# A change to a kernel

A Trainium2 kernel in raw Bass. Each change is traced through the code before it is run; then its result is given, and at the end why.

## The inputs

From the reference program:

~~~python
D_MODEL = 1024
BATCH = 1
SEQ = 1024
DEPTH = 2
CTX_LEN = 256
GRID_W = 64
F32 = jnp.float32
GLA_HEADS = 4
GLA_DK = 64
GLA_DV = 64
GLA_GATE_RANK = 16
GLA_GATE_NORM = 16.0
GLA_CHUNK = 64
DIFF_HEADS = 4
DIFF_DH = 32
DIFF_DV = 2 * DIFF_DH
SWA_HEADS = 8
SWA_KV_HEADS = 2
SWA_Q_PER_KV = SWA_HEADS // SWA_KV_HEADS
SWA_DH = 64
WINDOW = 128
BLOCK = 128
ROPE_BASE = 10000.0
GLA_QK_W = GLA_HEADS * GLA_DK
GLA_V_W = GLA_HEADS * GLA_DV
DIFF_QK_W = DIFF_HEADS * 2 * DIFF_DH
DIFF_V_W = DIFF_HEADS * DIFF_DV
SWA_Q_W = SWA_HEADS * SWA_DH
SWA_KV_W = SWA_KV_HEADS * SWA_DH
IN_SPLITS = (GLA_QK_W, GLA_QK_W, GLA_V_W, GLA_V_W, GLA_GATE_RANK, GLA_GATE_RANK,
             DIFF_QK_W, DIFF_QK_W, DIFF_V_W, SWA_Q_W, SWA_KV_W, SWA_KV_W)
IN_WIDTH = 2 * GLA_QK_W + 2 * GLA_V_W + 2 * GLA_GATE_RANK + 2 * DIFF_QK_W + DIFF_V_W + SWA_Q_W + 2 * SWA_KV_W
MIX_WIDTH = GLA_V_W + DIFF_V_W + SWA_Q_W
FFN_HIDDEN = ((8 * D_MODEL // 3 + 255) // 256) * 256
def setup_inputs(seed: int = 0) -> dict:
    key = jax.random.key(seed)
    ks = jax.random.split(key, 20)
    D = D_MODEL
    def nrm(k, shape, s):
        return jax.random.normal(k, shape, F32) * s
    return {
        'x': nrm(ks[0], (BATCH, SEQ, D), 1.0),
        'c': nrm(ks[1], (BATCH, D), 1.0),
        'ctx': nrm(ks[2], (BATCH, CTX_LEN, D), 1.0),
        'c_ctx': nrm(ks[3], (D,), 1.0),
        'w_ada': nrm(ks[4], (DEPTH, D, 6 * D), 0.5 * D ** -0.5),
        'b_ada': nrm(ks[5], (DEPTH, 6 * D), 0.02),
        'w_in': nrm(ks[6], (DEPTH, D, IN_WIDTH), D ** -0.5),
        'w_gla_gate': nrm(ks[7], (DEPTH, 2, GLA_GATE_RANK, GLA_QK_W), GLA_GATE_RANK ** -0.5),
        'b_gla_gate': nrm(ks[8], (DEPTH, 2, GLA_QK_W), 0.1),
        'gla_norm_g': 1.0 + nrm(ks[9], (DEPTH, GLA_DV), 0.02),
        'diff_lambda': nrm(ks[10], (DEPTH, 4, DIFF_DH), 0.1),
        'diff_norm_g': 1.0 + nrm(ks[11], (DEPTH, DIFF_DV), 0.02),
        'swa_sink': nrm(ks[12], (DEPTH, SWA_HEADS), 0.5),
        'w_out': nrm(ks[13], (DEPTH, MIX_WIDTH, D), MIX_WIDTH ** -0.5 * DN_BETA),
        'ln_g': 1.0 + nrm(ks[14], (DEPTH, 2, D), 0.02),
        'ln_b': nrm(ks[15], (DEPTH, 2, D), 0.02),
        'w_ffn_gate': nrm(ks[16], (DEPTH, D, FFN_HIDDEN), D ** -0.5),
        'w_ffn_up': nrm(ks[17], (DEPTH, D, FFN_HIDDEN), D ** -0.5),
        'w_ffn_down': nrm(ks[18], (DEPTH, FFN_HIDDEN, D), FFN_HIDDEN ** -0.5 * DN_BETA),
    }
def setup_inputs(seed=0):
    import zlib
    import numpy as np
    out = dict(_drawn_inputs(seed))
    spreads = {}
    factors = {'ctx': 5.035,
     'b_ada': 4.993,
     'w_gla_gate': 7.588,
     'b_gla_gate': 8.0,
     'gla_norm_g': 51.24,
     'diff_lambda': 8.0,
     'diff_norm_g': 44.266,
     'swa_sink': 200.0}
    for name, (base, spread) in spreads.items():
        noise = np.random.default_rng([zlib.crc32(name.encode()), seed]).standard_normal(out[name].shape)
        drawn = base * np.exp(spread * noise) if base else spread * noise
        out[name] = __import__('jax').numpy.asarray(drawn.astype(out[name].dtype))
    for name, factor in factors.items():
        out[name] = (out[name] * factor).astype(out[name].dtype)
    return out
~~~

## The kernel

This version passes the check below. Parts that the changes do not touch are left out, as marked.

~~~python
import math
from contextlib import ExitStack
import concourse.bass as bass
import concourse.mybir as mybir
F32 = mybir.dt.float32
F32R = mybir.dt.float32r
I32 = mybir.dt.int32
ALU = mybir.AluOpType
ACT = mybir.ActivationFunctionType
AX = mybir.AxisListType
P = 128
LAYERS = 2
D = 1024
KT = D // P
N_CTX, N_LAT = 256, 1024
T = N_CTX + N_LAT
CTX_TILES, LAT_TILES = N_CTX // P, N_LAT // P
TILES = CTX_TILES + LAT_TILES
BANK = 512
# ... lines 20 to 23 left out
FFN_GROUPS = FFN_TILES // 2
LATE_TILES = list(range(TILES - 4, TILES))
# ... lines 26 to 29 left out
IN_TILES = 15
# ... lines 31 to 41 left out
NCH = T // CH
LEVELS = [64, 32, 16, 8, 4, 2, 1]
DIFF_HEADS, DIFF_DH = 4, 32
EARLY_HEADS = 3
SWA_HEADS, SWA_Q_PER_KV, SWA_DH = 8, 4, 64
SWA_KEYS = N_CTX + 3 * P
Q_RING = 4
EPS = 1e-6
ALPHA = (2.0 * LAYERS) ** 0.25
def peeled(eng, first, end, body):
    body(first, True)
    if end - first > 1:
        with eng.Fori(first + 1, end) as i:
            body(i, False)
def wait_apart(eng, sem, value, passed):
    eng.wait_ge(sem, value)
    eng.sem_inc(passed, 1)
def wait_count(eng, sem, value):
    if not isinstance(value, int) or value > 0:
        eng.wait_ge(sem, value)
class Live:
    def __init__(self, r, units, before):
        self.r, self.units, self.before = r, units, before
# ... lines 65 to 71 stand in the diff
            step(i, r, Live(r, units, (i - first) * units))
    if end > first + inline:
# ... lines 74 to 81 stand in the diff
    def ps(name, shape):
        return ctx.enter_context(nc.psum_tensor(name, shape, F32))
    def sem(name):
        return nc.alloc_semaphore(phase + name)
    return sb, ps, sem
def product(pe, out, st_hi, st_lo, mv_hi, mv_lo, start, stop):
    pe.matmul(out, st_hi, mv_hi, start=start, stop=False)
# ... lines 89 to 91 left out
    sb, _, sem = allocators(nc, ctx, f"in_w{layer}_")
    nm = f"in_w{layer}_"
# ... lines 94 to 101 left out
    sb, _, sem = allocators(nc, ctx, f"ring{layer}_")
# ... lines 103 to 109 left out
def first_norm(nc, t, res):
    with nc.cleanup_on_exit(), ExitStack() as ctx:
        sb, ps, sem = allocators(nc, ctx, "first_")
        uhi, ulo, ident, silu_c, weights = res["uhi"], res["ulo"], res["ident"], res["silu_c"], res["in_weights"]
        MOD_CHUNKS = 4
        WR = 3
        TURNS = 3
        GROUPS = [range(0, 4), range(4, 8), range(8, TILES)]
        units = [(g, kp) for g in range(len(GROUPS)) for kp in range(KT // 2)]
# ... lines 119 to 121 left out
        W = sb("first_ada_w", [P, WR, KT, BANK])
        B = sb("first_ada_b", [P, MOD_CHUNKS, P])
        R = sb("first_rows", [P, MOD_CHUNKS, P])
        mods = sb("first_mods", [P, MOD_CHUNKS, 4, 2])
        h = sb("first_h", [P, TILES, D])
        stats = sb("first_stats", [P, TILES, 2, 6])
        mv = sb("first_mv", [P, TILES, 2])
        sd = sb("first_sd", [P, TILES])
        rstd = sb("first_rstd", [P, TILES])
        nmu = sb("first_nmu", [P, TILES])
        eps = sb("first_eps", [P, 1])
        TR = ps("first_tr", [P, TURNS, 2, BANK])
# ... lines 134 to 137 left out
        h_in = [sem(f"h_in{i}") for i in range(TILES)]
        product_done, row_done, rows_turned, mods_done = sem("product_done"), sem("row_done"), sem("rows_turned"), sem("mods_done")
        st_done, mv_done, sd_done, rs_done, nm_done = sem("st_done"), sem("mv_done"), sem("sd_done"), sem("rs_done"), sem("nm_done")
        normed, turned, u_done, hi_done, lo_pool, lo_dve = (
            sem("normed"), sem("turned"), sem("u_done"), sem("hi_done"), sem("lo_pool"), sem("lo_dve"))
# ... lines 143 to 147 left out
        def columns(u):
            tiles = GROUPS[units[u][0]]
            return slice(tiles[0] * P, (tiles[-1] + 1) * P)
        def parts(u):
            return slice(2 * units[u][1], 2 * units[u][1] + 2)
        def modulated(u):
            first = 2 * (u % 4)
            return W[:, 1 + u // 4 % 2, first:first + 2, 0:len(GROUPS[units[u][0]]) * P]
        def factor(which, k, stream):
            return mods[:, 2 * which + k // 4, k % 4, 1 - stream:2 - stream]
        @block.sync
        def _(sp):
            def load_tile(i):
                src = t["ctx"][i * P:(i + 1) * P, :] if i < CTX_TILES else t["x"][(i - CTX_TILES) * P:(i - CTX_TILES + 1) * P, :]
                sp.dma_start(h[:, i, :], src).then_inc(h_in[i], 16)
            def load_chunk(c):
# ... lines 164 to 166 left out
                for j in range(4):
                    part = slice(c * BANK + j * P, c * BANK + (j + 1) * P)
# ... lines 169 to 197 left out
        def _(pe):
# ... lines 199 to 211 left out
            def turn(u):
                g, kp = units[u]
                pe.wait_ge(normed, GROUPS[g][-1] + 1)
                if u >= TURNS:
                    pe.wait_ge(u_done, u - TURNS + 1)
                for kk in range(2):
                    for a, i in enumerate(GROUPS[g]):
                        mm = pe.transpose(TR[:, u % TURNS, kk, a * P:(a + 1) * P], h[:, i, (2 * kp + kk) * P:(2 * kp + kk + 1) * P], ident[:, :])
                mm.then_inc(turned, 1)
# ... lines 221 to 295 left out
def norm_tiles(nc, t, res, kind, layer, tiles, last):
    with nc.cleanup_on_exit(), ExitStack() as ctx:
        sb, ps, sem = allocators(nc, ctx, f"norm_{kind}{layer}_")
        nm = f"norm_{kind}{layer}_"
# ... lines 300 to 306 left out
        first_pair, end_pair = tiles[0] // 2, tiles[-1] // 2 + 1
# ... lines 308 to 311 left out
        uhi, ulo, ident = res["uhi"], res["ulo"], res["ident"]
# ... lines 313 to 330 left out
        TR = ps(nm + "tr", [P, 2, KT, P])
# ... lines 332 to 349 left out
        st_done, mv_done, sd_done, rs_done, nm_done, normed = (
            [sem(n + str(j)) for j in range(2)] for n in ("st_done", "mv_done", "sd_done", "rs_done", "nm_done", "normed"))
        centered, h_done = sem("centered"), sem("h_done")
        turned, u_done, u_hi, u_lo = sem("turned"), sem("u_done"), sem("u_hi"), sem("u_lo")
# ... lines 354 to 382 left out
        def stagger(eng, step):
            back = SPLIT if modulated else NEXT
            staggered(eng, first_pair, end_pair, 2, back, step, inline=end_pair - first_pair)
# ... lines 386 to 493 left out
            def inverse(i, u, j):
                s = u % 2
                dve.wait_ge(sd_done[j], count(i, u))
                dve.reciprocal(rstd[:, s, j:j + 1], sd[:, s, j:j + 1]).then_inc(rs_done[j], 1)
                dve.wait_ge(rs_done[j], count(i, u))
# ... lines 499 to 605 left out
            def step(i, r, live):
                if attn and live(0) and not first_tile(i, r):
                    s = r % 2
                    pool.wait_ge(mix_hi, count(i, r))
                    pool.tensor_tensor(mlo[:, s, :, :], mix[:, :, :], mhi[:, s, :, :].bitcast(F32), ALU.subtract).then_inc(mix_lo, 1)
                if modulated and live(SPLIT) and not late(i, r - SPLIT):
                    u, s = r - SPLIT, (r - SPLIT) % 2
                    at = bass.ds(i * 2 * P + u * P, P)
                    pool.wait_ge(u_hi, count(i, u))
                    pool.tensor_tensor(ulo[:, :, at], x[:, s, :].rearrange("p (k n) -> p k n", k=KT), uhi[:, :, at].bitcast(F32), ALU.subtract).then_inc(u_lo, 1)
# ... lines 616 to 621 left out
        sb, ps, sem = allocators(nc, ctx, f"in{layer}_")
        nm = f"in{layer}_"
        uhi, ulo, ident = res["uhi"], res["ulo"], res["ident"]
# ... lines 625 to 663 left out
        units = [0, 1, "A", "B"] + list(range(2, IN_TILES))
        LAST = IN_TILES - 1
# ... lines 666 to 979 left out
    nm = f"outproj{layer}_"
# ... lines 981 to 1000 left out
    nm = f"head{layer}_"
# ... lines 1002 to 1012 left out
    for part, dst in enumerate((ghi, glo)):
        sp.dma_start(dst.bitcast(F32), t["gates"][part, :, h, :, :]).then_inc(done, 16)
def load_keys_and_queries(sp, t, h, kq, done):
    for rows, a, b in ((slice(0, 64), T_GK, T_GQ), (slice(64, P), T_GQ, T_GK)):
# ... lines 1017 to 1024 left out
    sb, _, sem = allocators(nc, ctx, f"early{layer}_")
    nm = f"early{layer}_"
# ... lines 1027 to 1040 left out
    rows = slice(HEAD_DK + 64 * h, HEAD_DK + 64 * h + 64)
    for j, part in enumerate((0, 1, 0)):
        sp.dma_start(dst[32 * j:32 * j + 32, :, :].bitcast(F32), t["heads"][part, rows, 0:T].rearrange("(a p) n -> p a n", p=32)).then_inc(done, 16)
def load_differential_queries(sp, t, dst, column, done):
    for j, part in enumerate((0, 0, 1)):
# ... lines 1046 to 1049 left out
        sb, ps, sem = allocators(nc, ctx, f"gla{layer}_")
        nm = f"gla{layer}_"
        ident = res["ident"]
        H, STEPS, RING = 4, 5, 3
# ... lines 1054 to 1058 left out
        NA, t0 = NCH - C0, C0 * P
        head = res["head"][layer]
        square = head["lv"]
# ... lines 1062 to 1065 left out
        E = sb(nm + "E", [P, 2, 2, T])
# ... lines 1067 to 1071 left out
        V = sb(nm + "V", [P, NCH, 2 * P])
        KT_ = sb(nm + "KeT", [P, NCH, P])
        S = sb(nm + "S", [P, 2, NCH, HALF])
# ... lines 1075 to 1080 left out
        block_mean = sb(nm + "block_mean", [P, P])
        eps = sb(nm + "eps", [P, 1])
        sd = sb(nm + "sd", [P, 2, 2 * NCH])
        rs = sb(nm + "rs", [P, 2, 2 * NCH])
# ... lines 1085 to 1121 left out
        for name, engine in ((("output", H - 1), "act"), (("mean", 1), "act"), (("root", 1), "dve")):
            plan(name, engine, 1)
        at = {name: n for n, name in enumerate(order)}
# ... lines 1125 to 1314 left out
            def mean(i):
                s = slot(("mean", i))
                pe.wait_ge(squared, i + 1)
                pe.wait_ge(load["bm"], 16)
                for c in ASKED:
                    mm = pe.matmul(U[:, s, 2 * c:2 * c + 2], square[:, chunk(c)], block_mean[:, 0:P:HALF], start=True, stop=True)
                mm.then_inc(unit_done, 1)
            def root(i):
                s = slot(("root", i))
                pe.wait_ge(rs_done, i + 1)
                for c in ASKED:
                    for half, rows in enumerate((UP, DOWN)):
                        spread = rs[:, i, 2 * c + half:2 * c + half + 1].to_broadcast([P, HALF])
                        mm = pe.matmul(U[rows, s, chunk(c)], spread, ident[:, :], start=True, stop=True)
                mm.then_inc(unit_done, 1)
# ... lines 1330 to 1462 left out
            def weigh(g, k):
                if g >= NS:
                    return
                h, p = divmod(g, STEPS)
                ls = levels_of(g)
                if k >= max(1, len(ls)):
                    return
                dve.wait_ge(e_done, first_piece[g + 1])
                if p == 0:
                    dve.wait_ge(kq_in[h % 2], 64 * (h // 2 + 1))
                    if h >= 2:
                        dve.wait_ge(unit_done, made(("output", h - 2)))
                    dve.tensor_tensor(XAB[:, h % 2, 0, :], E[:, g % 2, 0, :], kq[h % 2][:, 1, :], ALU.mult).then_inc(x_dve, 1)
                else:
                    l = ls[k]
                    m, v = LEVELS[l], level_number(h, l)
                    if v >= RING:
                        dve.wait_ge(unit_done, made(("level",) + divmod(v - RING, len(LEVELS))))
                    dve.tensor_tensor(halves(X[:, v % RING, t0:], m)[:, :, 1, :], halves(E[:, g % 2, l % 2, t0:], m)[:, :, 1, :],
                                      halves(kq[h % 2][:, 1, t0:], m)[:, :, 1, :], ALU.mult).then_inc(x_dve, 1)
# ... lines 1483 to 1519 left out
                dve.tensor_tensor(out[:, i, t0:], out[:, i, t0:], U[:, at[("root", i)] % 2, t0:T], ALU.mult).then_inc(dve_took, 1)
# ... lines 1521 to 1553 left out
    sb, _, sem = allocators(nc, ctx, f"local{layer}_")
    nm = f"local{layer}_"
# ... lines 1556 to 1560 left out
        "V": sb(nm + "V", [P, TILES + 1, 2 * SWA_DH]),
# ... lines 1562 to 1566 left out
    for part in range(2):
# ... lines 1568 to 1572 left out
    for half in range(2):
        rows = slice(64 * half, 64 * half + 64)
# ... lines 1575 to 1578 left out
def sliding_window_attention(nc, t, res, layer, tiles):
    with nc.cleanup_on_exit(), ExitStack() as ctx:
        sb, ps, sem = allocators(nc, ctx, f"swa{layer}_")
        nm = f"swa{layer}_"
        ident = res["ident"]
        H, J = SWA_HEADS, SWA_Q_PER_KV
        LAG, RING, PTS = 2, 3, 9
        scale = SWA_DH ** -0.5
        groups = [(b, tile, g) for b, tile in enumerate(tiles) for g in range(2)]
# ... lines 1588 to 1591 left out
        khh, kll, qhl, bias, V, sink = (local[n] for n in ("khh", "kll", "qhl", "bias", "V", "sink"))
# ... lines 1593 to 1597 left out
        den = sb(nm + "den", [P, RING, J])
        es = sb(nm + "es", [P, RING, J])
        den2 = sb(nm + "den2", [P, RING, J])
        rden = sb(nm + "rden", [P, RING, J])
        pr = nc.alloc_sbuf_tensor_at(nm + "p", [P, RING, J, SWA_KEYS], F32, offset=early["start"])
        oT = nc.alloc_sbuf_tensor_at(nm + "oT", [P, 2, BANK], F32, offset=early["start"] + 4 * RING * J * SWA_KEYS)
        pT = sb(nm + "pT", [P, PTS, BANK])
        AR = 3
        W = nc.alloc_sbuf_tensor_at(nm + "ada_w", [P, AR, KT, BANK], F32, offset=outproj["start"])
        B = sb(nm + "ada_b", [P, AR, P])
# ... lines 1608 to 1610 left out
        SC = ps(nm + "scores", [P, 2, 2 * BANK])
        TR = ps(nm + "tr", [P, 2, BANK])
# ... lines 1613 to 1615 left out
        scores, shifted, exp_done = sem("scores"), sem("shifted"), sem("exp_done")
        sarg_done, es_done, den_done, rden_done, p_done = sem("sarg_done"), sem("es_done"), sem("den_done"), sem("rden_done"), sem("p_done")
        turned, act_copied, dve_copied, pv_done, o_done = sem("turned"), sem("act_copied"), sem("dve_copied"), sem("pv_done"), sem("o_done")
# ... lines 1619 to 1630 left out
        def chunks_at(b):
            first = sum(shares[:b])
# ... lines 1633 to 1655 left out
        def _(sp):
            def load_chunk(n):
# ... lines 1658 to 1663 left out
                for j in range(4):
                    part = slice(c * BANK + j * P, c * BANK + (j + 1) * P)
# ... lines 1666 to 1711 left out
        def _(pe):
# ... lines 1713 to 1729 left out
            def turn(m, c):
                x = first_turn[m] + c
                if c == 0:
                    pe.wait_ge(p_done, J * (m + 1))
                if x >= 2:
                    pe.wait_ge(act_copied if by_act(x - 2) else dve_copied, copies(x - 2, by_act(x - 2)))
                for j in range(J):
                    mm = pe.transpose(TR[:, x % 2, j * P:(j + 1) * P], pr[:, m % RING, j, c * P:(c + 1) * P], ident[:, :])
                mm.then_inc(turned, 1)
            def weigh(b, c):
                last = c == key_tiles[2 * b] - 1
                if c == 0 and b == 0:
                    pe.wait_ge(v_in, 16)
                if c == 0 and b >= 2:
                    pe.wait_ge(o_done, b - 1)
                if c == 0 and shares[b]:
                    pe.wait_ge(row_done, chunks_at(b)[-1] + 1)
                pe.wait_ge(act_copied, copies(first_turn[2 * b + 1] + c, True))
                pe.wait_ge(dve_copied, copies(first_turn[2 * b + 1] + c, False))
                for g in range(2):
                    x = first_turn[2 * b + g] + c
                    rows = slice(64 * g, 64 * g + 64)
                    mm = pe.matmul(O[rows, b % 2, :], V[:, key_tile(2 * b, c), rows], pT[:, x % PTS, :], start=(c == 0), stop=last)
                mm.then_inc(pv_done, 1)
# ... lines 1754 to 1778 left out
        def _(act):
# ... lines 1780 to 1788 left out
            def take(m, c):
                x = first_turn[m] + c
                act.wait_ge(turned, x + 1)
                if x >= PTS:
                    act.wait_ge(pv_done, weighed_before(x - PTS))
                act.copy(pT[:, x % PTS, :], TR[:, x % 2, :]).then_inc(act_copied, 1)
# ... lines 1795 to 1802 left out
            def store_chunk(n):
                l, c = chunks[n]
                act.wait_ge(row_done, n + 1)
                for j in range(4):
                    part = slice(c * BANK + j * P, c * BANK + (j + 1) * P)
# ... lines 1808 to 1841 left out
        def _(dve):
# ... lines 1843 to 1846 left out
            def shift(n, j):
                b, tile, g = groups[n]
# ... lines 1849 to 1852 left out
                if u >= 2:
                    dve.wait_ge(exp_done, u - 1)
                if j == 0 and n >= RING:
                    dve.wait_ge(es_done, n - RING + 1)
                dve.tensor_tensor_reduce(sneg[:, u % 2, 0:keys], SC[:, u % 2, 256:256 + keys], bias[:, variant(tile), 0:keys], -scale,
                                         nsink[:, h:h + 1], ALU.add, ALU.min, neg[:, n % RING, j:j + 1]).then_inc(shifted, 1)
            def sink_argument(n):
                g = groups[n][2]
                dve.wait_ge(shifted, J * (n + 1))
                dve.tensor_tensor(sarg[:, n % RING, :], sink[:, g * J:(g + 1) * J], neg[:, n % RING, :], ALU.add).then_inc(sarg_done, 1)
            def denominators(n):
                r = n % RING
                dve.wait_ge(es_done, n + 1)
                dve.wait_ge(exp_done, J * (n + 1))
                dve.tensor_tensor(den2[:, r, :], den[:, r, :], es[:, r, :], ALU.add).then_inc(den_done, 1)
# ... lines 1868 to 1870 left out
                dve.reciprocal(rden[:, r, :], den2[:, r, :]).then_inc(rden_done, 1)
            def take(m, c):
                x = first_turn[m] + c
                dve.wait_ge(turned, x + 1)
                if x >= PTS:
                    dve.wait_ge(pv_done, weighed_before(x - PTS))
                dve.tensor_copy(pT[:, x % PTS, :], TR[:, x % 2, :]).then_inc(dve_copied, 1)
            def row(b, n):
# ... lines 1879 to 1882 left out
                dve.tensor_tensor(R[:, n % AR, :], O[:, b % 2, k * P:(k + 1) * P], B[:, n % AR, :], ALU.add).then_inc(row_done, 1)
            for s in range(len(slots)):
# ... lines 1885 to 1892 left out
                if s >= 1 and c < turns_of(m) and not by_act(first_turn[m] + c):
                    take(m, c)
                if s >= 1 and c % 2 == 0 and chunk_of(m, c) is not None:
                    row(m // 2, chunk_of(m, c))
def differential_attention(nc, t, res, layer, tiles):
    with nc.cleanup_on_exit(), ExitStack() as ctx:
        sb, ps, sem = allocators(nc, ctx, f"diff{layer}_")
        nm = f"diff{layer}_"
        ident = res["ident"]
        H = DIFF_HEADS
        UN = 2 * H
        TURN, REST, WEIGH = 2, 3, 4
        lam_init = 0.8 - 0.6 * math.exp(-0.3 * layer)
        scale = DIFF_DH ** -0.5
        first_pair, end_pair = tiles[0] // 2, tiles[-1] // 2 + 1
        first_latent = CTX_TILES // 2
        KEYCH = [(0, 512), (512, 512), (1024, 256)]
        t0, tn = tiles[0] * P, len(tiles) * P
        ks = sb(nm + "k", [96, UN - 2 * EARLY_HEADS, T], F32R)
        early = res["early"]
        qs = [early["queries"], sb(nm + "q", [96, UN, P], F32R)]
        def key_rows(u):
            return early["keys"][:, u, :] if u < 2 * EARLY_HEADS else ks[:, u - 2 * EARLY_HEADS, :]
        V = sb(nm + "V", [P, TILES, 2 * P])
        lprod = sb(nm + "lprod", [P, 2, DIFF_DH])
        lsum = sb(nm + "lsum", [P, 2])
        lexp = sb(nm + "lexp", [P, 2])
        ldiff = sb(nm + "ldiff", [P, 1])
        nlam = sb(nm + "nlam", [P, 1])
        lamv, g1 = early["lamv"], early["g"]
        block_mean = sb(nm + "block_mean", [P, P])
        mx = sb(nm + "mx", [P, 2])
        ng = sb(nm + "negmax", [P, 2])
        den = sb(nm + "den", [P, 2, TILES, H])
        rden = sb(nm + "rden", [P, 2])
# ... lines 1928 to 1934 stand in the diff
        oT, stored = early["mixed"], early["diff_stored"]
        SC = ps(nm + "scores", [P, 2, 3 * BANK])
        TR = ps(nm + "tr", [P, 2, BANK])
        const_in, v_in = sem("const_in"), sem("v_in")
        k_in = early["k_in"] + [sem(f"k_in{h}") for h in range(EARLY_HEADS, H)]
        q_in = [early["q_in"], sem("q_in1")]
        lam, lam_exp = sem("lam"), sem("lam_exp")
        passed = sem("passed")
        scores, max_done, neg_done, exp_done, rden_done, ratio_done, w1_done, w_done = (
            sem("scores"), sem("max_done"), sem("neg_done"), sem("exp_done"), sem("rden_done"), sem("ratio_done"), sem("w1_done"), sem("w_done"))
        turned = [sem(f"turned{g}") for g in range(3)]
        copied = [sem(f"copied{g}") for g in range(3)]
        pv_done, half_done, o_done = sem("pv_done"), sem("half_done"), sem("o_done")
# ... lines 1948 to 1953 stand in the diff
            return (i - first_pair) * UN + u + 1
        def is_ctx(i):
            return isinstance(i, int) and i == 0
        def groups(i):
# ... lines 1958 to 1967 stand in the diff
            return bass.ds(i * 2 + u // H, 1)
        @block.sync
        def _(sp):
            def body(i, first):
                for s in range(2):
                    if not first:
                        sp.wait_ge(scores, 2 * (done(i, s * H + H - 1) - UN))
                    if not first or s:
                        load_differential_queries(sp, t, qs[s], i * 2 * P + s * P, q_in[s])
                    else:
                        for h in range(EARLY_HEADS, H):
                            load_differential_keys(sp, t, ks[:, 2 * (h - EARLY_HEADS):2 * (h - EARLY_HEADS) + 2, :], h, k_in[h])
            peeled(sp, first_pair, end_pair, body)
# ... lines 1981 to 1995 stand in the diff
                wait_count(pe, exp_done, 2 * (done(i, r) - 1) + c - 1)
                for a, n in KEYCH[:1 if is_ctx(i) else 3]:
# ... lines 1998 to 2003 stand in the diff
                        pe.wait_ge(q_in[r // H], (i - first_pair) * 48 + 48)
                    if isinstance(i, int):
                        pe.wait_ge(k_in[r % H], 48)
                    score(i, r, 0)
                if live(REST) and not is_ctx(i):
                    u = r - REST
# ... lines 2010 to 2016 stand in the diff
                    pe.wait_ge(copied[0], done(i, u))
# ... lines 2018 to 2030 stand in the diff
                    u = r - TURN
                    pe.wait_ge(w_done, done(i, u))
                    wait_count(pe, copied[0], done(i, u) - 1)
                    if not is_ctx(i):
                        wait_count(pe, copied[2], third(i, u) - 1)
                    turn(i, u, 0)
# ... lines 2037 to 2058 stand in the diff
                    act.wait_ge(neg_done, 2 * (done(i, r) - 1) + c + 1)
                    if c == 0:
# ... lines 2061 to 2092 stand in the diff
            def step(i, r, live):
                keys = (CTX_TILES if is_ctx(i) else TILES) * P
                if live(1):
                    u = r - 1
                    if is_ctx(i) or (live.starts and u < 4):
                        wait_count(pool, turned[1], done(i, u) - 4)
                    else:
                        pool.wait_ge(turned[2], third(i, u) - 4)
                    wait_apart(pool, ratio_done, done(i, u), passed)
                    w = W[:, u % 4, 0:keys]
# ... lines 2103 to 2109 stand in the diff
                dve.wait_ge(early["lam_in"], 48)
                for a in range(2):
                    dve.tensor_tensor(lprod[:, a, :], lamv[:, 2 * a, :], lamv[:, 2 * a + 1, :], ALU.mult).then_inc(lam, 1)
                dve.tensor_scalar(g1[:, :], g1[:, :], 1.0 - lam_init, None, ALU.mult).then_inc(lam, 1)
                dve.wait_ge(lam, 3)
                dve.reduce_sum(lsum[:, :], lprod[:, :, :], AX.X).then_inc(lam, 1)
                dve.wait_ge(lam_exp, 1)
                dve.tensor_tensor(ldiff[:, :], lexp[:, 1:2], lexp[:, 0:1], ALU.subtract).then_inc(lam, 1)
                dve.wait_ge(lam, 5)
                dve.tensor_scalar(nlam[:, :], ldiff[:, :], -lam_init, None, ALU.add).then_inc(lam, 1)
                dve.wait_ge(lam, 6)
            def maximum(i, r, c):
                keys = (CTX_TILES if is_ctx(i) else TILES) * P
# ... lines 2123 to 2168 stand in the diff
        nm = f"ffn{layer}_"
        uhi, ulo, ident = res["uhi"], res["ulo"], res["ident"]
        outproj, late_h, norm_gate = res["outproj"], res["late_h"], res["norm_gate"]
        G = FFN_GROUPS
        passes = [[CHUNKS[0]] if last else [CHUNKS[0], CHUNKS[2]], [CHUNKS[1]]]
        WIDTH = sum(tn for _, tn in passes[0])
        Q = 2 * G
# ... lines 2176 to 2178 left out
        normed_tiles = sorted(tt for t0, tn in passes[0] for tt in range(t0 // P, (t0 + tn) // P))
        NT = len(normed_tiles)
        left_tiles = [tt for t0, tn in passes[1] for tt in range(t0 // P, (t0 + tn) // P)]
        NL = len(left_tiles)
# ... lines 2183 to 2214 left out
        TR = res["sums"][:, 1, :].rearrange("p (k n) -> p k n", n=P)
# ... lines 2216 to 2227 left out
        nm_done, normed = sem("nm_done"), sem("normed")
        turned, u_done, u_hi, u_lo, u_rest = sem("turned"), sem("u_done"), sem("u_hi"), sem("u_lo"), sem("u_rest")
# ... lines 2230 to 2238 left out
        turns = [TR[:, :, :], GT[:, :, :].rearrange("p a (k n) -> p (a k) n", n=P)]
# ... lines 2240 to 2250 left out
        def turned_of(k):
            return turns[(k - NT) % 2] if k >= NT else TR
        def chunks_of(q, f):
            return passes[q // G]
        def columns(q, f, c):
            first = sum(tn for _, tn in chunks_of(q, f)[:c])
            return slice(first, first + chunks_of(q, f)[c][1])
# ... lines 2258 to 2292 left out
        def _(sp):
            def load_weight(q, j):
# ... lines 2295 to 2299 left out
                first = (q % G * 6 + j) * P
# ... lines 2301 to 2544 left out
            def turn(k):
                pe.wait_ge(normed, k + 1)
                if k == 0:
                    pe.wait_ge(late_u, LATE)
                if k > NT:
                    pe.wait_ge(u_done, k - 1)
                for i in range(KT):
                    mm = pe.transpose(turned_of(k)[:, i, :], x_of(k)[:, i * P:(i + 1) * P], ident[:, :])
                mm.then_inc(turned, 1)
# ... lines 2554 to 2664 left out
            def inverse(k, j):
                dve.wait_ge(sd_done[j], k + 1)
                if j == 1 and k:
                    dve.wait_ge(normed, k)
                dve.reciprocal(rstd[:, j:j + 1], sd[:, j:j + 1]).then_inc(rs_done[j], 1)
                dve.wait_ge(rs_done[j], k + 1)
# ... lines 2671 to 2824 left out
def build(nc, t):
    with ExitStack() as outer:
        outer.enter_context(nc.allow_non_contiguous_dma(reason="columns of modulation and gate biases: a few KB"))
        ident = outer.enter_context(nc.sbuf_tensor("ident", [P, P], F32))
        res = {"ident": ident, "silu_c": outer.enter_context(nc.sbuf_tensor("silu_c", [P, KT, 2], F32))}
# ... lines 2830 to 2836 left out
        def operand(ctx, name):
            res["uhi"] = ctx.enter_context(nc.sbuf_tensor(name + "_uhi", [P, KT, T], F32R))
            res["ulo"] = ctx.enter_context(nc.sbuf_tensor(name + "_ulo", [P, KT, T], F32R))
        everything = list(range(TILES))
        res["head"] = [first_head_buffers(nc, layer) for layer in range(LAYERS)]
        for layer in range(LAYERS):
# ... lines 2843 to 2851 left out
            with nc.cleanup_on_exit():
# ... lines 2853 to 2860 left out
                with nc.cleanup_on_exit(), ExitStack() as ctx:
                    operand(ctx, f"second{layer}")
                    res["ring"] = raw_ring(nc, ctx, layer)
                    with ExitStack() as inner:
                        res["late_h"] = inner.enter_context(nc.sbuf_tensor(f"late{layer}_h", [P, len(LATE_TILES), D], F32))
                        res["norm_gate"] = nc.alloc_sbuf_tensor_at(f"norm_gate{layer}", [P, 2, D], F32, offset=nc.sbuf_base)
                        res["sums"] = inner.enter_context(nc.psum_tensor(f"sums{layer}", [P, 2, D], F32))
# ... lines 2868 to 2882 left out
    rows = N_LAT // grid_w
# ... lines 2884 to 2923 left out
    at = np.cumsum([0, 256, 256, 256, 256, 16, 16, 256, 256, 256, 512, 128, 128])
    gq, gk, gv, go, z, _, dq, dk, dv, sq, sk, sv = [np.arange(a, b) for a, b in zip(at[:-1], at[1:])]
    z = np.arange(at[4], at[4] + 2 * GATE_RANK)
    turn = np.concatenate([np.arange(0, 16), np.arange(32, 48), np.arange(16, 32), np.arange(48, 64)])
    sq = np.concatenate([sq[h * 64 + turn] for j in range(4) for h in (j, 4 + j)])
    sk = np.concatenate([sk[h * 64 + turn] for h in range(2)])
    columns = np.concatenate([gq, gk, go, dq, dk, sq, sk])
# ... lines 2931 to 2933 left out
    groups = [tiled(np.asarray(w)).reshape(LAYERS, FFN_GROUPS, 2, P, D) for w in (w_ffn_gate, w_ffn_up)]
# ... lines 2935 to 2962 left out
~~~

## The check

Each version is built for the chip and then run in the instruction-level simulator with its race detector on. The run must end, and the outputs must be finite and agree with the reference within bounds. A version can fail by a data race, a semaphore race, a deadlock, NaN or inf, wrong values, a read of memory that it has not written, or a refusal by the build. The simulator fills memory that was never written with NaN and refuses most reads of bytes that still belong to an earlier tile.

## Change 1, to the kernel above

~~~diff
--- before.py
+++ after.py
@@ -65,7 +65,7 @@
         self.starts = before == 0
     def __call__(self, lag):
         return self.r - lag < self.units and (self.before is None or self.r - lag >= -self.before)
-def staggered(eng, first, end, units, lag, step, inline=1):
+def staggered(eng, first, end, units, lag, step, inline=1, drain=True):
     inline = min(inline, end - first)
     for i in range(first, first + inline):
         for r in range(units):
@@ -74,8 +74,9 @@
         with eng.Fori(first + inline, end) as i:
             for r in range(units):
                 step(i, r, Live(r, units, None))
-    for r in range(units, units + lag):
-        step(end - 1, r, Live(r, units, (end - 1 - first) * units))
+    if drain:
+        for r in range(units, units + lag):
+            step(end - 1, r, Live(r, units, (end - 1 - first) * units))
 def allocators(nc, ctx, phase):
     def sb(name, shape, dt=F32):
         return ctx.enter_context(nc.sbuf_tensor(name, shape, dt))
@@ -1928,7 +1929,6 @@
         ratio = sb(nm + "ratio", [P, 2])
         dsq = sb(nm + "dsq", [P, TILES, H])
         ms = sb(nm + "ms", [P, 2, TILES, 2])
-        rs = sb(nm + "rs", [P, 2, TILES, 2])
         E = sb(nm + "e", [P, 4, 2, T])
         W = sb(nm + "w", [P, 4, T])
         WT = sb(nm + "wT", [P, 2, T])
@@ -1948,6 +1948,7 @@
         dsq_done, sq_done, mean_done, ms_done, rms_done, inv_done, spread_done, normed = (
             sem("dsq_done"), sem("sq_done"), sem("mean_done"), sem("ms_done"), sem("rms_done"), sem("inv_done"), sem("spread_done"),
             sem("normed"))
+        sq0_done, root_set = sem("sq0_done"), sem("root_set")
         block = ctx.enter_context(nc.Block())
         units = (end_pair - first_pair) * UN
         def done(i, u):
@@ -1958,10 +1959,24 @@
             return [(0, 1), (1, 1)] if is_ctx(i) else [(0, 3), (3, 4), (7, 3)]
         def third(i, u):
             return done(i, u) - (first_latent - first_pair) * UN
-        def stagger(eng, step):
+        def stagger(eng, step, drain):
             if first_pair < first_latent:
                 staggered(eng, first_pair, first_latent, UN, WEIGH, step)
-            staggered(eng, first_latent, end_pair, UN, WEIGH, step)
+            staggered(eng, first_latent, end_pair, UN, WEIGH, step, drain=drain)
+        last_pair, last_tile = end_pair - 1, TILES - 1
+        BEFORE, LAST, ALL = tiles[:-1], tiles[-1:], tiles
+        def third_of(u):
+            return SC[:, 1, (u - 6) * BANK:(u - 6) * BANK + 3 * P]
+        def weighed(u):
+            return SC[:, 0, (u - 5) * BANK:(u - 5) * BANK + P] if u in (5, 6) else TR[:, 1, 0:P]
+        def means(i, part):
+            bank = TR[:, 0, :] if part == LAST else SC[:, 1 - i, 2 * BANK:3 * BANK]
+            return bank[:, 0:2 * len(part)]
+        def columns(part):
+            return slice(part[0] * P, (part[-1] + 1) * P)
+        def of_tiles(part):
+            return slice(part[0], part[-1] + 1)
+        BY_BANK = [[c for c in tiles if c * P // BANK == b] for b in range(3)]
         def first_step(i, r):
             return isinstance(i, int) and i == first_pair and r == 0
         def tile_of(i, u):
@@ -1981,15 +1996,15 @@
             load_local_keys_and_values(sp, t, res["local"], layer)
             for b in range(Q_RING):
                 load_local_queries(sp, t, res["local"], b, tiles[b])
-            for i in range(2):
-                sp.wait_ge(normed, i + 1)
+            for i in (1, 0):
+                sp.wait_ge(normed, 1 if i else 1 + len(BY_BANK))
                 sp.dma_start(t["mix"][(2 + i) * P:(3 + i) * P, t0:t0 + tn], oT[:, i, t0:t0 + tn]).then_inc(stored, 16)
         @block.tensor
         def _(pe):
-            def turn(i, u, g):
+            def turn(i, u, g, out=None):
                 a, n = groups(i)[g]
                 for c in range(n):
-                    mm = pe.transpose(TR[:, g % 2, c * P:(c + 1) * P], W[:, u % 4, (a + c) * P:(a + c + 1) * P], ident[:, :])
+                    mm = pe.transpose((TR[:, g % 2, :] if out is None else out)[:, c * P:(c + 1) * P], W[:, u % 4, (a + c) * P:(a + c + 1) * P], ident[:, :])
                 mm.then_inc(turned[g], 1)
             def score(i, r, c):
                 h = r % H
@@ -1998,6 +2013,23 @@
                     n = min(n, N_CTX) if is_ctx(i) else n
                     mm = pe.matmul(SC[:, c, a:a + n], qs[r // H][:, 2 * h + c, :], key_rows(2 * h + c)[:, a:a + n], start=True, stop=True)
                 mm.then_inc(scores, 1)
+            def weigh(i, u, out):
+                h = u % H
+                n = (groups(i)[-1][0] + groups(i)[-1][1]) // 2
+                for c in range(n):
+                    for half in range(2):
+                        k = half * n + c
+                        mm = pe.matmul(out[64 * half:64 * half + 64, :], V[:, k, 64 * h:64 * h + 64],
+                                       WT[:, u % 2, k * P:(k + 1) * P], start=(c == 0), stop=(c == n - 1))
+                mm.then_inc(pv_done, 1)
+            def mean(i, part):
+                for n, c in enumerate(part):
+                    mm = pe.matmul(means(i, part)[:, 2 * n:2 * n + 2], E[:, 0, i, c * P:(c + 1) * P], block_mean[:, 0:P:64], start=True, stop=True)
+                mm.then_inc(mean_done, 1)
+            def spread(i, part):
+                for c in part:
+                    mm = pe.matmul(SC[:, i, c * P:(c + 1) * P], E[:, 1, i, c * P:(c + 1) * P], ident[:, :], start=True, stop=True)
+                return mm
             def step(i, r, live):
                 if live(0):
                     if r % H == 0:
@@ -2010,7 +2042,7 @@
                     pe.wait_ge(copied[0], done(i, u))
                     turn(i, u, 2)
                 if live(WEIGH):
-                    u, h = r - WEIGH, (r - WEIGH) % H
+                    u = r - WEIGH
                     if isinstance(i, int) and i == first_pair and u == 0:
                         pe.wait_ge(v_in, 16)
                     pe.wait_ge(copied[1], done(i, u) + (1 if live(REST) else 0))
@@ -2018,13 +2050,7 @@
                     wait_count(pe, o_done, done(i, u) - 1)
                     if not is_ctx(i):
                         pe.wait_ge(copied[2], third(i, u))
-                    n = (groups(i)[-1][0] + groups(i)[-1][1]) // 2
-                    for c in range(n):
-                        for half in range(2):
-                            k = half * n + c
-                            mm = pe.matmul(TR[64 * half:64 * half + 64, 1, 0:P], V[:, k, 64 * h:64 * h + 64],
-                                           WT[:, u % 2, k * P:(k + 1) * P], start=(c == 0), stop=(c == n - 1))
-                    mm.then_inc(pv_done, 1)
+                    weigh(i, u, TR[:, 1, 0:P])
                 if live(0):
                     score(i, r, 1)
                 if live(TURN):
@@ -2037,22 +2063,63 @@
                     wait_count(pe, copied[1], done(i, u) - 1)
                     wait_count(pe, o_done, done(i, u) - (1 if live.starts and u == 0 else 2))
                     turn(i, u, 1)
-            stagger(pe, step)
+            stagger(pe, step, False)
+            i = last_pair
+            pe.wait_ge(copied[0], done(i, 5))
+            turn(i, 5, 2)
+            pe.wait_ge(copied[1], done(i, 5))
+            pe.wait_ge(o_done, done(i, 3))
+            pe.wait_ge(copied[2], third(i, 4))
+            weigh(i, 4, TR[:, 1, 0:P])
+            pe.wait_ge(w_done, done(i, 6))
+            pe.wait_ge(copied[2], third(i, 5))
+            turn(i, 6, 0)
+            pe.wait_ge(o_done, done(i, 4))
+            turn(i, 6, 1)
+            pe.wait_ge(exp_done, 2 * units)
+            turn(i, 6, 2, third_of(6))
+            weigh(i, 5, weighed(5))
+            pe.wait_ge(copied[0], done(i, 6))
+            pe.wait_ge(copied[1], done(i, 6))
+            pe.wait_ge(copied[2], third(i, 6))
+            weigh(i, 6, weighed(6))
+            pe.wait_ge(w_done, done(i, 7))
+            for g in range(3):
+                turn(i, 7, g, third_of(7) if g == 2 else None)
             pe.wait_ge(const_in, 16)
-            for i in range(2):
-                pe.wait_ge(sq_done, i + 1)
-                for c in tiles:
-                    mm = pe.matmul(TR[:, i, 2 * c:2 * c + 2], E[:, 0, i, c * P:(c + 1) * P], block_mean[:, 0:P:64], start=True, stop=True)
-                mm.then_inc(mean_done, 1)
-            for i in range(2):
-                pe.wait_ge(inv_done, i + 1)
-                for c in tiles:
-                    for half in range(2):
-                        mm = pe.matmul(SC[64 * half:64 * half + 64, i, c * P:(c + 1) * P], rs[:, i, c, half:half + 1].to_broadcast([P, 64]), ident[:, :], start=True, stop=True)
-                mm.then_inc(spread_done, 1)
+            pe.wait_ge(sq_done, 1)
+            mean(1, BEFORE)
+            for g in range(2):
+                pe.wait_ge(copied[g], done(i, 7))
+            pe.wait_ge(copied[2], third(i, 7))
+            weigh(i, 7, weighed(7))
+            pe.wait_ge(sq0_done, 1)
+            mean(0, ALL)
+            pe.wait_ge(sq_done, 2)
+            mean(1, LAST)
+            pe.wait_ge(o_done, units)
+            pe.wait_ge(inv_done, 1)
+            pe.wait_ge(ms_done, 2)
+            spread(1, BEFORE)
+            pe.wait_ge(inv_done, 2)
+            spread(1, LAST).then_inc(spread_done, 1)
+            pe.wait_ge(inv_done, 3)
+            for part in BY_BANK:
+                spread(0, part).then_inc(spread_done, 1)
         @block.scalar
         def _(act):
             act.dma_start(V[:, :, :], t["vals"][0:T, V_DIFF:V_DIFF + 2 * P].rearrange("(c p) f -> p c f", p=P)).then_inc(v_in, 16)
+            def take(i, u, g, src=None):
+                a, n = groups(i)[g]
+                act.wait_ge(turned[g], third(i, u) if g == 2 else done(i, u))
+                if g == 0:
+                    wait_count(act, pv_done, done(i, u) - 2)
+                act.copy(WT[:, u % 2, a * P:(a + n) * P], (TR[:, g % 2, :] if src is None else src)[:, 0:n * P]).then_inc(copied[g], 1)
+            def square(part):
+                act.activation(E[:, 0, 1, columns(part)], oT[:, 1, columns(part)], ACT.Square).then_inc(sq_done, 1)
+            def root(i, part, n):
+                act.wait_ge(ms_done, n)
+                act.activation(ms[:, i, of_tiles(part), :], ms[:, i, of_tiles(part), :], ACT.Sqrt).then_inc(rms_done, 1)
             def step(i, r, live):
                 keys = (CTX_TILES if is_ctx(i) else TILES) * P
                 def exponentials(c):
@@ -2061,32 +2128,33 @@
                         wait_count(act, w_done, done(i, r) - 4)
                     act.activation(E[:, r % 4, c, 0:keys], SC[:, c, 0:keys], ACT.Exp, bias=ng[:, c:c + 1], scale=-1.0,
                                    accum_out=den[:, c, tile_of(i, r), r % H:r % H + 1].rearrange("p a b -> p (a b)")).then_inc(exp_done, 1)
-                def take(u, g):
-                    a, n = groups(i)[g]
-                    act.wait_ge(turned[g], third(i, u) if g == 2 else done(i, u))
-                    if g == 0:
-                        wait_count(act, pv_done, done(i, u) - 2)
-                    act.copy(WT[:, u % 2, a * P:(a + n) * P], TR[:, g % 2, 0:n * P]).then_inc(copied[g], 1)
                 if live(0):
                     exponentials(0)
                 if live(TURN):
-                    take(r - TURN, 0)
-                    take(r - TURN, 1)
+                    take(i, r - TURN, 0)
+                    take(i, r - TURN, 1)
                 if live(0):
                     exponentials(1)
                 if live(TURN) and not is_ctx(i):
-                    take(r - TURN, 2)
+                    take(i, r - TURN, 2)
                 if first_step(i, r):
                     act.wait_ge(lam, 4)
                     act.activation(lexp[:, :], lsum[:, :], ACT.Exp).then_inc(lam_exp, 1)
-            stagger(act, step)
+            stagger(act, step, False)
+            act.wait_ge(o_done, units - 4)
+            act.wait_ge(w_done, units - 3)
+            square(BEFORE)
+            for u in (6, 7):
+                for g in range(3):
+                    take(last_pair, u, g, third_of(u) if g == 2 else None)
+                if u == 6:
+                    act.wait_ge(dsq_done, 1)
+                    act.activation(lexp[:, 0:1], dsq[:, last_tile, 0:1], ACT.Sqrt).then_inc(root_set, 1)
+            root(1, BEFORE, 1)
             act.wait_ge(o_done, units)
-            act.wait_ge(w_done, units)
-            for i in range(2):
-                act.activation(E[:, 0, i, t0:t0 + tn], oT[:, i, t0:t0 + tn], ACT.Square).then_inc(sq_done, 1)
-            for i in range(2):
-                act.wait_ge(ms_done, i + 1)
-                act.activation(ms[:, i, tiles[0]:, :], ms[:, i, tiles[0]:, :], ACT.Sqrt).then_inc(rms_done, 1)
+            square(LAST)
+            root(0, ALL, 2)
+            root(1, LAST, 3)
         @block.gpsimd
         def _(pool):
             pool.dma_start(block_mean[:, :], t["block_mean"]).then_inc(const_in, 16)
@@ -2103,7 +2171,7 @@
                     pool.tensor_scalar(w, E[:, u % 4, 1, 0:keys], ratio[:, u % 2:u % 2 + 1], 1.0, ALU.mult, ALU.mult).then_inc(w1_done, 1)
                     pool.wait_ge(w1_done, done(i, u))
                     pool.tensor_tensor(w, w, E[:, u % 4, 0, 0:keys], ALU.add).then_inc(w_done, 1)
-            stagger(pool, step)
+            stagger(pool, step, True)
         @block.vector
         def _(dve):
             def difference():
@@ -2123,46 +2191,67 @@
                 n = 2 * (done(i, r) - 1) + c + 1
                 dve.wait_ge(scores, n)
                 dve.tensor_scalar(SC[:, c, 0:keys], SC[:, c, 0:keys], -scale, 3e38, ALU.mult, ALU.min, accum_out=ng[:, c:c + 1]).then_inc(neg_done, 1)
+            def factor(i, u):
+                b = u % 2
+                at = (tile_of(i, u), slice(u % H, u % H + 1))
+                dve.wait_ge(exp_done, 2 * done(i, u))
+                dve.reciprocal(rden[:, b:b + 1], den[:, 1, at[0], at[1]].rearrange("p a b -> p (a b)")).then_inc(rden_done, 1)
+                dve.wait_ge(rden_done, done(i, u))
+                wait_count(dve, w_done, done(i, u) - 2)
+                dve.scalar_tensor_tensor(ratio[:, b:b + 1], den[:, 0, at[0], at[1]].rearrange("p a b -> p (a b)"), nlam[:, 0:1], rden[:, b:b + 1], ALU.mult, ALU.mult).then_inc(ratio_done, 1)
+            def gather(i, u, src):
+                h = u % H
+                rows, other = slice(64 * (h % 2), 64 * (h % 2) + 64), slice(64 - 64 * (h % 2), 128 - 64 * (h % 2))
+                at = bass.ds(i * 2 * P + u // H * P, P)
+                dve.wait_ge(pv_done, done(i, u))
+                dve.tensor_copy(oT[rows, h // 2, at], src[rows, :]).then_inc(half_done, 1)
+                dve.wait_ge(half_done, done(i, u))
+                dve.tensor_tensor(oT[rows, h // 2, at], oT[rows, h // 2, at], src[other, :], ALU.add).then_inc(o_done, 1)
+            def with_eps(i, part, n):
+                dve.wait_ge(mean_done, n)
+                dve.scalar_tensor_tensor(ms[:, i, of_tiles(part), :], dsq[:, of_tiles(part), 2 * i:2 * i + 2], EPS,
+                                         means(i, part).rearrange("p (c a) -> p c a", a=2), ALU.mult, ALU.add).then_inc(ms_done, 1)
+            def inverse(i, part, n):
+                dve.wait_ge(rms_done, n)
+                dve.reciprocal(E[:, 1, i, columns(part)].rearrange("p (m n) -> p m n", n=64),
+                               ms[:, i, of_tiles(part), :].rearrange("p c a -> p (c a)").unsqueeze(2).to_broadcast([P, 2 * len(part), 64])).then_inc(inv_done, 1)
+            def scale_by(i, part, n):
+                o = oT[:, i, columns(part)]
+                dve.wait_ge(spread_done, n)
+                dve.scalar_tensor_tensor(o, o, g1[:, 0:1], SC[:, i, columns(part)], ALU.mult, ALU.mult).then_inc(normed, 1)
             def step(i, r, live):
                 if live(0):
                     maximum(i, r, 0)
                 if live(1):
-                    u, b = r - 1, (r - 1) % 2
-                    at = (tile_of(i, u), slice(u % H, u % H + 1))
-                    dve.wait_ge(exp_done, 2 * done(i, u))
-                    dve.reciprocal(rden[:, b:b + 1], den[:, 1, at[0], at[1]].rearrange("p a b -> p (a b)")).then_inc(rden_done, 1)
-                    dve.wait_ge(rden_done, done(i, u))
-                    wait_count(dve, w_done, done(i, u) - 2)
-                    dve.scalar_tensor_tensor(ratio[:, b:b + 1], den[:, 0, at[0], at[1]].rearrange("p a b -> p (a b)"), nlam[:, 0:1], rden[:, b:b + 1], ALU.mult, ALU.mult).then_inc(ratio_done, 1)
+                    factor(i, r - 1)
                 if live(WEIGH):
-                    u = r - WEIGH
-                    h = u % H
-                    rows, other = slice(64 * (h % 2), 64 * (h % 2) + 64), slice(64 - 64 * (h % 2), 128 - 64 * (h % 2))
-                    at = bass.ds(i * 2 * P + u // H * P, P)
-                    dve.wait_ge(pv_done, done(i, u))
-                    dve.tensor_copy(oT[rows, h // 2, at], TR[rows, 1, 0:P]).then_inc(half_done, 1)
-                    dve.wait_ge(half_done, done(i, u))
-                    dve.tensor_tensor(oT[rows, h // 2, at], oT[rows, h // 2, at], TR[other, 1, 0:P], ALU.add).then_inc(o_done, 1)
+                    gather(i, r - WEIGH, TR[:, 1, 0:P])
                 if live(0):
                     maximum(i, r, 1)
                     if first_step(i, r):
                         difference()
             dve.wait_ge(early["gla_stored"], 32)
-            stagger(dve, step)
+            stagger(dve, step, False)
             seen = slice(tiles[0], TILES)
+            factor(last_pair, 7)
             dve.tensor_tensor(dsq[:, seen, :], den[:, 0, seen, :], den[:, 0, seen, :], ALU.mult).then_inc(dsq_done, 1)
+            gather(last_pair, 4, TR[:, 1, 0:P])
+            for u in (5, 6):
+                gather(last_pair, u, weighed(u))
+            dve.wait_ge(o_done, units - 2)
+            dve.wait_ge(w_done, units - 2)
+            dve.tensor_tensor(E[:, 0, 0, columns(ALL)], oT[:, 0, columns(ALL)], oT[:, 0, columns(ALL)], ALU.mult).then_inc(sq0_done, 1)
             dve.wait_ge(dsq_done, 1)
-            for i in range(2):
-                dve.wait_ge(mean_done, i + 1)
-                dve.scalar_tensor_tensor(ms[:, i, seen, :], dsq[:, seen, 2 * i:2 * i + 2], EPS,
-                                         TR[:, i, 2 * tiles[0]:2 * TILES].rearrange("p (c a) -> p c a", a=2), ALU.mult, ALU.add).then_inc(ms_done, 1)
-            for i in range(2):
-                dve.wait_ge(rms_done, i + 1)
-                dve.reciprocal(rs[:, i, seen, :], ms[:, i, seen, :]).then_inc(inv_done, 1)
-            for i in range(2):
-                o = oT[:, i, t0:t0 + tn]
-                dve.wait_ge(spread_done, i + 1)
-                dve.scalar_tensor_tensor(o, o, g1[:, 0:1], SC[:, i, t0:t0 + tn], ALU.mult, ALU.mult).then_inc(normed, 1)
+            with_eps(1, BEFORE, 1)
+            gather(last_pair, 7, weighed(7))
+            inverse(1, BEFORE, 1)
+            with_eps(0, ALL, 2)
+            with_eps(1, LAST, 3)
+            inverse(1, LAST, 3)
+            inverse(0, ALL, 2)
+            scale_by(1, ALL, 1)
+            for n, part in enumerate(BY_BANK):
+                scale_by(0, part, 2 + n)
 def swiglu(nc, t, res, layer, last):
     with nc.cleanup_on_exit(), ExitStack() as ctx:
         sb, ps, sem = allocators(nc, ctx, f"ffn{layer}_")
~~~

### Trace

1. The hunks, in order:
   - `staggered` gains `drain=True`, and the tail loop becomes conditional.
   - `rs` is dropped.
   - `sq0_done` and `root_set` are added.
   - `stagger` takes `drain`. Helpers `third_of`, `weighed`, `means`, `columns`, `of_tiles` and `BY_BANK` name regions of SC and TR.
   - Sync stores half 1 first, on `normed` 1, then half 0 on 4.
   - PE gets `weigh`, `mean`, `spread` and a hand-written drain with new PSUM targets.
   - ACT gets `take`, `square`, `root` and a hand-written drain that writes `lexp`.
   - Pool keeps its drain.
   - DVE gets `factor`, `gather`, `with_eps`, `inverse`, `scale_by` and a new tail, using E slots 0 and 1 as scratch.

2. Does the hand drain cover exactly the missing work? The last pair is i=4, with UN=8 and `done(4,7)=units`. At r=7 PE runs `turn(5,0)`, `turn(5,1)`, `turn(4,2)` and `weigh(3)`. What remains is turn 5 group 2, turns 6 and 7, and weighs 4 to 7, all present once. ACT at r=7 has taken all three groups of unit 5; 6 and 7 remain and are looped. DVE has done factor 6 and gather 3; factor 7 and gathers 4 to 7 remain and are present. Pool has only `live(1)`, so its r=8 does unit 7. `first_pair < first_latent` keeps the default drain for the context pair. The coverage is complete.

3. PSUM map: SC[:,0] is banks 0–2, SC[:,1] banks 3–5, TR banks 6–7 (numbered relatively). `weighed(5)` is bank 0, `weighed(6)` bank 1, `weighed(7)` bank 7. `third_of(6)` is bank 3, `third_of(7)` bank 4. `means(1,BEFORE)` is bank 2, `means(0,ALL)` bank 5, `means(1,LAST)` bank 6. The Trainium skill's PSUM page says two engines in one bank and quadrant at once collide, so each reuse needs a wait.

4. First reuses.
   - `turn(5,2)` into bank 6 follows `copied[0]` done(5).
   - `weigh(4)` into bank 7 follows `copied[1]` done(5) and o_done done(3); its WT slot 0 is complete by `copied[2]` third(4).
   - `turn(6,0)` into bank 6 follows `copied[2]` third(5).
   - `turn(6,1)` into bank 7 follows o_done done(4).
   - Banks 0–5 are opened by `pe.wait_ge(exp_done, 2 * units)`, which also implies that the DVE `maximum` writes are over.
   - `turn(7,0)` and `turn(7,1)` follow `copied[0]` and `copied[1]` of unit 6.
   - `weigh(7)` into bank 7 follows `copied[1]` done(7).

   Each is ordered.

5. WT reuse: does `take(6,0)` overwrite slot 0 before `weigh(4)` has read it? It waits pv_done `done(6)-2`, which is done(4). `take(7,0)` waits done(5), for slot 1. `weigh(5)` has had `copied[2]` third(5). Closed, the other two takes following in ACT's FIFO.

6. E as scratch: slot 0 belonged to unit 4 and slot 1 to unit 5. `square(BEFORE)` writes `E[:,0,1]` after `w_done` units-3 = done(4), when Pool has finished unit 4. It reads oT of heads 2 and 3 up to tile 8; `o_done` units-4 = done(3) covers tile 8's last head. DVE's `E[:,0,0]` square waits o_done and w_done units-2 = done(5), covering heads 0 and 1 of tile 9. `inverse` writes `E[:,1,...]` later on the same DVE queue, after that w_done wait, so unit 5's readers are finished. `square(LAST)` waits o_done units. No scratch write is early.

7. Counts, with possible crossed indices as the suspicion.
   - PE issues mean (1,BEFORE), (0,ALL), (1,LAST), giving mean_done 1, 2, 3. DVE uses 1, 2, 3 for the same parts.
   - ms_done is incremented in that order, and roots wait 1, 2, 3 in that order.
   - rms_done is likewise; `inverse(1,LAST,3)` runs before `inverse(0,ALL,2)`, and 3 already implies 2.
   - inv_done is then (1,BEFORE)=1, (1,LAST)=2, (0,ALL)=3, matching PE's waits before the spreads.
   - spread_done is 1 for half 1, then 2, 3, 4; `scale_by` uses 1 and `2 + n`.
   - normed totals 4 = `1 + len(BY_BANK)`. With tiles 2–9, bank 0 still has tiles 2 and 3, so the total stays 4.

   The counts agree.

8. Do spreads overwrite unread data? `spread(1,BEFORE)` touches columns up to 1152, so bank 5 holding `means(0,ALL)`; `ms_done` 2 has passed. Bank 2 with `means(1,BEFORE)` was read at ms_done 1. Banks 0 and 1 were read by gathers 5 and 6, covered by o_done units. Banks 3 and 4 were read by ACT under `copied[2]` third(6) and third(7). `scale_by(1,...)` reads banks 3–5 after `spread(1,LAST)`, while PE writes 0–2; later scales trail PE by a bank. No collision.

9. Deadlock walk.
   - ACT's square(BEFORE) needs gather 3 and Pool's unit 4, both independent of the tail.
   - PE's wait on o_done done(4) needs DVE past factor 7 and dsq, which need exponentials issued in the loop and w_done done(5).
   - ACT's `dsq_done` wait after unit 6's takes is met by DVE before any gather of the tail.
   - PE's mean(1,BEFORE) precedes weigh 7 and needs only sq_done 1.
   - DVE's with_eps(1,BEFORE) then gather 7 needs ACT's takes of 7, which precede `root(1,BEFORE,1)`.
   - That root precedes ACT's o_done units wait, so inverse 1 follows gather 7 safely.
   - Then square(LAST), mean(1,LAST), with_eps and roots run forward.
   - `sq0_done` needs gathers 5 and 6, whose weighs PE has already issued.

   No cycle appears.

10. Values. `mean` now packs column 2n by enumeration and `with_eps` reads `0:2*len(part)` beside `dsq[:, of_tiles(part), 2*i:2*i+2]`, so tiles line up. `inverse` writes each reciprocal 64 times: 2·len groups of 64 equal len·128 columns. `spread` multiplies E transposed by the identity, giving at row m, token n the reciprocal of ms for n and m's half. This equals the removed two-half broadcast. All E rows read were written by `inverse`.

11. Legality: the transposes and matmuls write fp32 within one bank (384 or 128 columns). The new PSUM readers are DVE and ACT only, and `scale_by` and `with_eps` have one PSUM tensor each. `reciprocal` on a zero-step input view uses `unsqueeze(2).to_broadcast`; the view has three dimensions and only the source repeats. `lexp[:, 0:1]` is overwritten by ACT's early Sqrt; its DVE reader finished in `difference()`, behind `lam` 5, long before dsq_done. `dsq[:, last_tile, 0:1]` was just written. `root_set` has no waiter, which is harmless. Removing `rs` frees 160 bytes.

12. Output: sync sends half 1 after normed 1, when `scale_by(1, ALL, 1)` has covered all its columns, and half 0 after all three parts. `stored` still gets two increments of 16. The ACT reads of oT precede the scaling through sq_done, mean and spread_done.

13. Nothing found stands as a fault. The riskiest new access is `spread(1, BEFORE)` over bank 5, where half 0's means lie; `pe.wait_ge(ms_done, 2)` closes it. Residual doubt lies in the builder's handling of the broadcast view. The forecast is a pass.

Verdict before the run: it passes the check (chance of passing: 86 in 100).

### Result

The version passed the check.

## Why change 1 passed

A near version failed with a data race:

~~~text
PsumBankConflict: PSUM bank conflict (core 0): DVE READ(diff0_scores) and the earlier PE WRITE(diff0_scores) both use PSUM bank 5, partitions 64-95, and nothing orders them: the earlier instruction is PE instruction #3708 and engine DVE is only synchronized with PE instructions through #3698.
Prior Instruction I-6197 :  PE Matmult out=[dt.float32@diff0_scores_set+199296:[[3072, 64], [1, 128]]] in=[dt.float32@diff0_wT_set+1152:[[2560, 128], [1, 128]], dt.float32@diff0_V_set+2432:[[2560, 128], [1, 64]]] start_tensor_calc=False stop_tensor_calc=True tile_size=(128, 64) tile_position=(0, 64)  update:S[diff0_pv_done]++1
[cut]
~~~

From that version to this one (the hunks that bear on the fault; 4 others are left out):

~~~diff
--- before.py
+++ after.py
@@ -1969,12 +1969,13 @@
             return SC[:, 1, (u - 6) * BANK:(u - 6) * BANK + 3 * P]
         def weighed(u):
-            return SC[:, 1, 2 * BANK + (u - 5) * P:2 * BANK + (u - 4) * P]
+            return SC[:, 0, (u - 5) * BANK:(u - 5) * BANK + P] if u in (5, 6) else TR[:, 1, 0:P]
         def means(i, part):
-            return SC[:, i, 2 * BANK + 3 * P + 2 * part[0]:2 * BANK + 3 * P + 2 * part[-1] + 2]
+            bank = TR[:, 0, :] if part == LAST else SC[:, 1 - i, 2 * BANK:3 * BANK]
+            return bank[:, 0:2 * len(part)]
         def columns(part):
             return slice(part[0] * P, (part[-1] + 1) * P)
         def of_tiles(part):
             return slice(part[0], part[-1] + 1)
-        FIRST_HALF, SECOND_HALF = tiles[:len(tiles) // 2], tiles[len(tiles) // 2:]
+        BY_BANK = [[c for c in tiles if c * P // BANK == b] for b in range(3)]
         def first_step(i, r):
             return isinstance(i, int) and i == first_pair and r == 0
~~~

The place most easily broken is the hand-written drain, where PE now runs `weigh(i, 5, ...)` and `weigh(i, 6, ...)` with no `o_done` wait between them. Inside the loop each weigh waited `o_done` at `done(i, u) - 1`. What replaces that wait is the address: `weighed` puts unit 5 in bank 0 and unit 6 in bank 1 of `SC[:, 0]`, and unit 7 in `TR[:, 1, 0:P]`.

The near version had `SC[:, 1, 2 * BANK + (u - 5) * P:...]`, so all three units shared bank 5 in disjoint columns. Its message names bank 5, partitions 64-95, and PE instruction #3708. That matmul reads V at 2432 = 9·256 + 128 and WT at 1152 = 9·128: chunk 9, head 2, WT slot 0, so it is unit 6's last matmul. DVE is synchronized only through #3698, ten earlier, and one weigh has ten matmuls. The DVE read is therefore likely the `tensor_copy` of `gather(last_pair, 5, ...)`, whose rows are 64-127.

The deciding rule is the Trainium skill's PSUM page: two engines in one bank and quadrant at once collide, even at disjoint columns. The message agrees. Unit 7's bank is safe because `turn(i, 6, 1)` waited for `o_done` of unit 4, `turn(i, 7, 1)` follows a wait for `copied[1]` of unit 6, and `weigh(i, 7, ...)` waits for `copied[1]` of unit 7.

The trace in hindsight. The forecast was right. Steps 3 and 4 decided it: the bank map gives `weighed(5)` bank 0 and `weighed(6)` bank 1, and step 4 gives a wait for each reuse that it lists; it leaves out `means(1, LAST)` in bank 6, which the `copied[0]` wait of unit 7 orders. The trace did not say outright that no wait separates unit 6's weigh from unit 5's gather.

Step 9 is false in "needs only sq_done 1": `mean(1, BEFORE)` also stands behind `pe.wait_ge(const_in, 16)` and the `w_done` wait of unit 7. Step 11 is false in "384 or 128 columns": each `mean` matmul writes 2 columns, and the transposes of group 1 together fill 512. Step 1 is false in saying that all the helpers name regions of SC and TR: `of_tiles` slices `ms` and `dsq`. None of these alters the conclusion.

Step 13 ranks bank 5's means as the riskiest access; the near run failed elsewhere, on a weigh against a DVE read, likely a gather's. The pass settles for the simulator the doubt about the broadcast view in `reciprocal`; the chip is not run.

To carry over. When a drain drops the wait between successive matmul groups whose results another engine reads, check that neighbouring groups lie in different PSUM banks, not merely in different columns of one bank.
